# A change to a kernel

A Trainium2 kernel in raw Bass. Each change is traced through the code before it is run; then its result is given, and at the end why.

## The inputs

From the reference program:

~~~python
D_MODEL = 1024
BATCH = 1
SEQ = 256
DEPTH = 2
PLE_DIM = 256
MIX_WIDTH = D_MODEL
RET_HEAD_DIM = 128
RET_HEADS = (MIX_WIDTH // 2) // RET_HEAD_DIM
RET_WIDTH = RET_HEADS * RET_HEAD_DIM
MOBA_HEAD_DIM = 128
MOBA_HEADS = (MIX_WIDTH - RET_WIDTH) // MOBA_HEAD_DIM
MOBA_WIDTH = MOBA_HEADS * MOBA_HEAD_DIM
SPLIT_SIZES = [RET_WIDTH] * 4 + [MOBA_WIDTH] * 4
IN_WIDTH = sum(SPLIT_SIZES)
RET_CHUNK = 128
MOBA_BLOCK = 256
MOBA_TOPK = 3
MOBA_Q_CHUNK = 64
N_BUCKETS = 32
MAX_DISTANCE = 2048
ROPE_THETA = 10000.0
EPS = 1e-6
NEG_INF = -1e30
N_EVEN = (DEPTH + 1) // 2
N_ODD = DEPTH // 2
N_VRES = max(N_EVEN - 1, 0)
MIX_HALF = D_MODEL // 2
RW_WIDTH = MIX_HALF
RW_HEAD_DIM = 64
RW_HEADS = RW_WIDTH // RW_HEAD_DIM
RW_DECAY_RANK = 64
RW_ICLR_RANK = 64
RW_GATE_RANK = 128
RW_VRES_RANK = 32
RW_SHIFT_COLS = 3 * RW_WIDTH + RW_DECAY_RANK + RW_ICLR_RANK + RW_GATE_RANK
RW_LN_EPS = 64e-5
POOL_WIDTH = MIX_HALF
POOL_WINDOWS = (2, 4, 8, 16)
POOL_GROUPS = len(POOL_WINDOWS)
def setup_inputs(seed=0):
    out = dict(first_inputs(seed))
    for name, value in second_inputs(seed + 1).items():
        if name != "x":
            out[name + "_2"] = value
    return out
def setup_inputs(seed=0):
    import zlib
    import numpy as np
    out = dict(_drawn_inputs(seed))
    spreads = {}
    factors = {'ret_norm_g': 3.928,
     'q_norm_g': 8.0,
     'k_norm_g': 8.0,
     'ple_norm_g': 3.144,
     'norm_mix_g_2': 4.44,
     'norm_ffn_g_2': 4.589,
     'rw_w2_2': 5.876,
     'rw_a0_2': 5.714,
     'rw_k_k_2': 53.288,
     'rw_k_a_2': 4.792,
     'rw_ln_g_2': 59.417,
     'rw_ln_b_2': 8.0,
     'pool_scale_2': 7.602,
     'da_q_norm_2': 44.338,
     'da_k_norm_2': 21.554,
     'da_lam_q1_2': 3.786,
     'da_lam_k1_2': 4.448,
     'da_lam_q2_2': 4.761,
     'da_lam_k2_2': 3.936,
     'da_subln_2': 64.0,
     's5_a_re_2': 64.0,
     's5_a_im_2': 64.0,
     's5_log_step_2': 64.0,
     's5_b_re_2': 64.0,
     's5_b_im_2': 64.0,
     's5_c_re_2': 64.0,
     's5_c_im_2': 64.0,
     'moe_b_group_2': 8.0,
     'moe_b_expert_2': 8.0}
    for name, (base, spread) in spreads.items():
        noise = np.random.default_rng([zlib.crc32(name.encode()), seed]).standard_normal(out[name].shape)
        drawn = base * np.exp(spread * noise) if base else spread * noise
        out[name] = jnp.asarray(drawn.astype(out[name].dtype))
    for name, factor in factors.items():
        out[name] = (out[name] * factor).astype(out[name].dtype)
    return out
~~~

## The kernel

This version passes the check below. Parts that the changes do not touch are left out, as marked.

~~~python
from contextlib import ExitStack
import numpy as np
import concourse.bass as bass
from concourse import mybir
P = 128
S = 256
TT = S // P
D = 1024
KT = D // P
HALF = 512
HT = HALF // P
DEPTH = 2
# ... lines 13 to 53 left out
def shape_constants():
# ... lines 55 to 57 left out
    c["ident"] = np.eye(P)
# ... lines 59 to 122 left out
def ring_chunks():
# ... lines 124 to 132 left out
    out += [("s5_w_glu", 0, 0, HALF, HT)]
# ... lines 134 to 146 left out
class Program:
    def __init__(self, nc, A, out, wheres, ctx):
# ... lines 149 to 154 left out
        self.hT = sb("hT", [P, KT, S])
        self.mix = sb("mix", [P, SW])
        self.mixn = self.mix[:, 0:TT * D].rearrange("p (a d) -> p a d", a=TT)
        self.mixT = self.mix[:, TT * D:].rearrange("p (k t) -> p k t", k=KT)
# ... lines 159 to 163 left out
        self.ps = [self.banks[:, b * 512:(b + 1) * 512] for b in range(8)]
# ... lines 165 to 181 left out
        self.extra = [[self.arena[:, EXTRA_AT:EXTRA_AT + SW]], [self.arena[:, EXTRA_AT + SW:EXTRA_AT + 2 * SW]],
                      [self.mix[:, :]],
                      [self.hT[:, :, :].rearrange("p k t -> p (k t)"), self.arena[:, SPLIT_AT:SPLIT_AT + 2048]]]
# ... lines 185 to 218 left out
def bank2(ps):
    return ps[:, :].rearrange("p (a t) -> p a t", a=2)
def stage_norm(g, name, gain, s_gain=None):
# ... lines 222 to 225 left out
    ident = g.con("ident")
    def act(eng):
        for tt in range(TT):
# ... lines 229 to 233 left out
    def dve(eng):
# ... lines 235 to 238 left out
        for tt in range(TT):
# ... lines 240 to 242 left out
        for b in range(4):
            eng.wait_ge(s_tr, b + 1)
            dst = g.hT[:, 2 * b:2 * b + 2, :]
            if gain is None:
                eng.tensor_copy(dst, bank2(g.ps[b])).then_inc(s_hT, 1)
            else:
                col = gain[:, 2 * b:2 * b + 2].unsqueeze(2).to_broadcast([P, 2, S])
                eng.tensor_tensor(dst, bank2(g.ps[b]), col, ALU.mult).then_inc(s_hT, 1)
    def pe(eng):
        eng.wait_ge(s_xs, TT)
        for b in range(4):
            for kk in range(2):
                for tt in range(TT):
                    k = 2 * b + kk
                    ins = eng.transpose(g.ps[b][:, kk * S + tt * P:kk * S + tt * P + P],
                                        g.xs[:, tt, k * P:(k + 1) * P], ident)
# ... lines 259 to 262 left out
def stage_mixT(g, name, ks):
    s_tr, s_done = g.sem(name + "_transposed"), g.sem(name + "_mixT")
    ident = g.con("ident")
    def pe(eng):
        for b in range(len(ks) // 2):
            for kk in range(2):
                for tt in range(TT):
                    k = ks[2 * b + kk]
                    ins = eng.transpose(g.ps[b][:, kk * S + tt * P:kk * S + tt * P + P],
                                        g.mixn[:, tt, k * P:(k + 1) * P], ident)
            ins.then_inc(s_tr, 1)
    def act(eng):
        for b in range(len(ks) // 2):
            eng.wait_ge(s_tr, b + 1)
            k = ks[2 * b]
            eng.copy(g.mixT[:, k:k + 2, :], bank2(g.ps[b])).then_inc(s_done, 1)
# ... lines 279 to 285 left out
        ins = pe.matmul(bank, lhsT[:, k, tt * P:(tt + 1) * P], w[:, k, n], start=(k == 0), stop=(k == k_all - 1))
    return ins
def first_layer(g, l, c0):
    nc, A, ps = g.nc, g.A, g.ps
# ... lines 290 to 309 left out
    ident = g.con("ident")
    raw = g.mixT
    mqk = g.xs
    mqkT = g.mixT
    s_par = g.sem(n_ + "_params_landed")
    s_prj, s_ev = g.sem(n_ + "_projected"), g.sem(n_ + "_evacuated")
# ... lines 316 to 337 left out
    with nc.Block() as block:
# ... lines 339 to 348 left out
        def _(act):
            n_act(act)
            def copy_out(u):
                ch, half = IN_ORDER[u // 2], u % 2
                bank = ps[unit_bank[u]]
                act.wait_ge(s_prj, u + 1)
                if ch < 2:
                    ins = act.copy(raw[:, 4 * ch + 2 * half:4 * ch + 2 * half + 2, :], bank2(bank))
                elif ch == 2:
                    ins = act.copy(rv[:, half, :], bank[:, :])
                elif ch == 3:
                    ins = act.activation(g.mixn[:, half, 0:HALF], bank[:, :], ACT.Silu)
                elif ch < 6:
                    ins = act.copy(mqk[:, half, (ch - 4) * HALF:(ch - 3) * HALF], bank[:, :])
                elif ch == 6:
                    ins = act.copy(mv[:, half, :], bank[:, :])
                else:
                    ins = act.activation(g.mixn[:, half, HALF:D], bank[:, :], ACT.Silu)
                ins.then_inc(s_ev, 1)
# ... lines 368 to 373 left out
            for u in range(12):
                copy_out(u)
            act.wait_ge(s_mean, 1)
            act.activation(qr, qs, ACT.Sqrt).then_inc(s_root, 1)
            for b in range(4):
                act.wait_ge(s_qkt, b + 1)
                act.activation(mqkT[:, 2 * b:2 * b + 2, :], bank2(ps[b]), ACT.Copy,
                               scale=qkg[:, 2 if b < 2 else 1:3 if b < 2 else 2]).then_inc(s_qkT, 1)
            copy_out(12)
            copy_out(13)
            act.wait_ge(s_o, RH)
            for tt in range(TT):
                act.copy(tmp[:, tt * HALF:(tt + 1) * HALF], ps[6 + tt][:, :]).then_inc(s_oe, 1)
            moba_exps(0)
            copy_out(14)
            act.wait_ge(s_var, 1)
            act.activation(std, var, ACT.Sqrt).then_inc(s_std, 1)
            copy_out(15)
            for h in range(RH):
# ... lines 393 to 395 left out
                act.copy(pbT[h % 2], ps[2 + h % 2][:, 0:384]).then_inc(s_pT, 1)
        @block.vector
        def _(dve):
# ... lines 399 to 401 left out
            for b in range(4):
# ... lines 403 to 407 left out
                link(dve, dve.tensor_tensor(t2, bank2(ps[b]), con["sin"].unsqueeze(1).to_broadcast([P, 2, S]), ALU.mult))
                dve.tensor_tensor(rqk[:, two, :], t1, t2, ALU.add).then_inc(s_rotd, 1)
                dve.wait_ge(s_rotd, b + 1)
            dve.wait_ge(s_ev, 8)
# ... lines 412 to 451 left out
            dve.wait_ge(s_ev, 14)
# ... lines 453 to 455 left out
            dve.wait_ge(s_ev, 16)
# ... lines 457 to 466 left out
        def _(pe):
            def project(u):
                ch, half = IN_ORDER[u // 2], u % 2
                bank = ps[unit_bank[u]]
                w = g.chunk(pe, c0 + u // 2)
                if 4 <= u < 14:
                    pe.wait_ge(s_ev, u - 3)
                if ch < 2:
                    for hh in range(2):
                        h = 2 * half + hh
                        for k in range(KT):
                            ins = pe.matmul(bank[:, hh * S:(hh + 1) * S], w[:, k, h * P:(h + 1) * P], g.hT[:, k, :],
                                            start=(k == 0), stop=(k == KT - 1))
                else:
                    for k in range(KT):
                        ins = pe.matmul(bank[:, :], g.hT[:, k, half * P:(half + 1) * P], w[:, k, :],
                                        start=(k == 0), stop=(k == KT - 1))
                ins.then_inc(s_prj, 1)
            n_pe(pe)
            n_ready(pe)
            for u in range(6):
                project(u)
            pe.wait_ge(s_ev, 4)
            for b in range(4):
                pe.matmul(bank2(ps[b]), con["rot"], raw[:, 2 * b:2 * b + 2, :], start=True, stop=True).then_inc(s_rot, 1)
            for u in range(6, 12):
                project(u)
            pe.wait_ge(s_qkn, TT)
            pe.wait_ge(s_rotd, 4)
            for b in range(4):
                for hh in range(2):
                    for tt in range(TT):
                        j = 2 * b + hh
                        ins = pe.transpose(ps[b][:, hh * S + tt * P:hh * S + tt * P + P],
                                           mqk[:, tt, j * P:(j + 1) * P], ident)
                ins.then_inc(s_qkt, 1)
            project(12)
# ... lines 504 to 519 left out
            project(13)
            pe.wait_ge(s_ev, 12)
# ... lines 522 to 530 left out
            pe.wait_ge(s_ev, 14)
# ... lines 532 to 534 left out
            project(14)
            project(15)
            for h in range(RH):
# ... lines 538 to 540 left out
                for j in range(3):
                    ins = pe.transpose(ps[2 + h % 2][:, j * P:(j + 1) * P], pb[h % 2][:, j * P:(j + 1) * P], ident)
# ... lines 543 to 557 left out
    s_e, s_ev, s_g, s_gs, s_gu = (g.sem(n_ + k) for k in ("_e", "_e_copied", "_gate", "_gate_sigmoid", "_gate_used"))
# ... lines 559 to 562 left out
    sig = [tmp[:, 0:512], tmp[:, 512:1024]]
    with nc.Block() as block:
# ... lines 565 to 568 left out
        def _(act):
            m_act(act)
            act.wait_ge(s_pt2, 1)
            act.copy(pT, bank2(ps[0])).then_inc(s_pT2, 1)
            for j in range(4):
                act.wait_ge(s_e, j + 1)
                act.copy(e[:, j // 2, (j % 2) * 512:(j % 2 + 1) * 512], ps[j][:, :]).then_inc(s_ev, 1)
            act.wait_ge(s_ev, 4)
# ... lines 577 to 584 left out
            for j in range(4):
# ... lines 586 to 588 left out
                act.activation(sig[j % 2], ps[4 + j][:, :], ACT.Sigmoid).then_inc(s_gs, 1)
        @block.vector
        def _(dve):
# ... lines 592 to 605 left out
            for j in range(4):
# ... lines 607 to 609 left out
                g.dve_steps.link(dve, dve.tensor_tensor(e[:, tt, cols], e[:, tt, cols], sig[j % 2], ALU.mult))
                dve.tensor_tensor(g.x[:, tt, cols], g.x[:, tt, cols], e[:, tt, cols], ALU.add).then_inc(s_gu, 1)
        @block.tensor
        def _(pe):
            m_pe(pe)
            m_ready(pe)
            for j in range(4):
                ch, tt = divmod(j, 2)
                ins = project_natural(g, pe, c0 + 8 + ch, g.mixT, ps[4 + j][:, :], tt, slice(0, 512))
                ins.then_inc(s_y, 1)
            for kk in range(2):
                for tt in range(TT):
                    ins = pe.transpose(ps[0][:, kk * S + tt * P:kk * S + tt * P + P], ptok[:, tt, kk * P:(kk + 1) * P], ident)
# ... lines 623 to 627 left out
            pe.wait_ge(s_ev, 4)
# ... lines 629 to 631 left out
            for j in range(4):
                ch, tt = divmod(j, 2)
                ins = project_natural(g, pe, c0 + 11 + ch, g.hT, ps[4 + j][:, :], tt, slice(0, 512))
# ... lines 635 to 637 left out
def even_layer(g, c0):
    nc, A, ps = g.nc, g.A, g.ps
    g.at = 0
    ident = g.con("ident")
# ... lines 642 to 656 left out
    L, E, a, kk = tiles(), tiles(), tiles(), tiles()
    vn = g.take(TT * HALF).rearrange("p (a n) -> p a n", a=TT)
    gn = g.take(TT * HALF).rearrange("p (a n) -> p a n", a=TT)
    mixT_flat = g.mixT[:, :, :].rearrange("p k t -> p (k t)")
# ... lines 661 to 664 left out
    s_prj, s_ev, s_sh = g.sem("even_projected"), g.sem("even_evacuated"), g.sem("even_shifted")
# ... lines 666 to 674 left out
    dT = g.mixT[:, 0:4, :]
# ... lines 676 to 679 left out
    s_th, s_zz, s_sg, s_aa = g.sem("even_tanh"), g.sem("even_z"), g.sem("even_sigmoids"), g.sem("even_a")
# ... lines 681 to 686 left out
    with nc.Block() as block:
# ... lines 688 to 701 left out
        def _(act):
            def copy_out(u):
                bank = ps[4 + u % 4]
                act.wait_ge(s_prj, u + 1)
                if u < 7:
                    if u >= 2:
                        act.wait_ge(s_sh, u - 1)
                    ins = act.copy(ub[u % 2][:, :, 1:257], bank2(bank))
                else:
                    ins = act.copy(upool[:, u - 7, :], bank[:, :])
                ins.then_inc(s_ev, 1)
            n_act(act)
            act.wait_ge(s_z, 2)
            for u in range(7):
                copy_out(u)
            act.wait_ge(s_sh, 7)
            act.activation(dg[0:64, 0, :], dg[0:64, 0, :], ACT.Tanh).then_inc(s_th, 1)
            act.activation(dg[:, 1, :], dg[:, 1, :], ACT.Sigmoid).then_inc(s_th, 1)
            copy_out(7)
            act.wait_ge(s_zz, 1)
            for n in range(4):
                act.activation(lw[:, n, :], ps[n // 2][:, (n % 2) * S:(n % 2 + 1) * S], ACT.Sigmoid,
                               bias=w0[:, n:n + 1]).then_inc(s_sg, 1)
            act.wait_ge(s_zz, 2)
            for n in range(4):
                act.activation(a[:, n, :], ps[2 + n // 2][:, (n % 2) * S:(n % 2 + 1) * S], ACT.Sigmoid,
                               bias=a0[:, n:n + 1]).then_inc(s_aa, 1)
            copy_out(8)
            act.wait_ge(s_vt, 2)
            for tt in range(TT):
                act.copy(gn[:, tt, :], ps[4 + tt][:, :]).then_inc(s_cp, 1)
                act.copy(vn[:, tt, :], ps[6 + tt][:, :]).then_inc(s_cp, 1)
            act.wait_ge(s_ss, 2)
            for i in range(2):
                act.activation(tmp[:, 2 * i:2 * i + 2, :], bank2(ps[i]), ACT.Sqrt).then_inc(s_rt, 1)
# ... lines 737 to 743 left out
            for q in range(2):
                act.wait_ge(s_pd, q + 1)
                act.copy(dT[:, 2 * q:2 * q + 2, :], bank2(ps[4 + q])).then_inc(s_pdc, 1)
            for q in range(4):
                act.wait_ge(s_py, q // 2 + 1)
                act.activation(g.mixT[:, 4 + q, :], ps[6 + q // 2][:, (q % 2) * S:(q % 2 + 1) * S], ACT.Copy,
                               scale=pscale[:, q:q + 1]).then_inc(s_pyc, 1)
            for b in range(4):
                act.wait_ge(s_kt, b + 1)
                tt = b % 2
                act.copy(xsn[:, tt, (b // 2) * HALF:(b // 2 + 1) * HALF], ps[b][:, :]).then_inc(s_kc, 1)
            act.wait_ge(s_bo, 1)
            g.act_steps.link(act, act.copy(bonus, ps[4][:, 0:16]))
        @block.vector
        def _(dve):
# ... lines 759 to 762 left out
            for u in range(7):
                dve.wait_ge(s_ev, u + 1)
# ... lines 765 to 779 left out
            link(dve, dve.tensor_tensor(kk, k, bc(k_k), ALU.mult))
            dve.tensor_tensor(tmp, kk, kk, ALU.mult).then_inc(s_sq, 1)
            link(dve, dve.tensor_scalar(one_ka, k_a, -1.0, 1.0, ALU.mult, ALU.add))
            dve.wait_ge(s_sg, 4)
# ... lines 784 to 791 left out
            link(dve, dve.tensor_tensor(kk, kk, tmp, ALU.mult))
# ... lines 793 to 798 left out
            link(dve, dve.tensor_tensor(a, a, kk, ALU.mult))
# ... lines 800 to 802 left out
            dve.scalar_tensor_tensor(out=flat(kk), in0=flat(kk), scalar=-1.0, in1=flat(E), op0=ALU.mult, op1=ALU.mult)\
# ... lines 804 to 809 left out
        def _(pe):
            def project(u):
                bank = ps[4 + u % 4]
                ch = u // 2 if u < 6 else (3 if u == 6 else 4)
                w = g.chunk(pe, c0 + ch)
                if u >= 4:
                    pe.wait_ge(s_ev, u - 3)
                if u < 7:
                    for i in range(2):
                        n = (2 * (u % 2) + i if u < 6 else i) * P
                        for kt in range(KT):
                            ins = pe.matmul(bank[:, i * S:(i + 1) * S], w[:, kt, n:n + P], g.hT[:, kt, :],
                                            start=(kt == 0), stop=(kt == KT - 1))
                else:
                    ins = project_natural(g, pe, c0 + ch, g.hT, bank[:, :], u - 7, slice(0, 512))
                ins.then_inc(s_prj, 1)
            n_pe(pe)
            n_ready(pe)
            for u in range(8):
                project(u)
# ... lines 830 to 838 left out
            project(8)
            pe.wait_ge(s_ev, 8)
            for tt in range(TT):
                for n in range(4):
                    pe.transpose(ps[6 + tt][:, n * P:(n + 1) * P], v[:, n, tt * P:(tt + 1) * P], ident)
            pe.wait_ge(s_ev, 9)
# ... lines 845 to 847 left out
            pe.wait_ge(s_sg, 4)
            for i in range(2):
                pe.matmul(bank2(ps[i]), g.con("head64"), tmp[:, 2 * i:2 * i + 2, :], start=True, stop=True).then_inc(s_ss, 1)
# ... lines 851 to 871 left out
            for b in range(4):
# ... lines 873 to 877 left out
                for n in range(4):
                    ins = pe.transpose(ps[b][:, n * P:(n + 1) * P], src[:, n, tt * P:(tt + 1) * P], ident)
# ... lines 880 to 888 left out
    TTr = g.hT[:, :, :].rearrange("p k t -> p (k t)").rearrange("p (a h t) -> p a h t", a=TT, h=8)
# ... lines 890 to 898 left out
    with nc.Block() as block:
        @block.scalar
        def _(act):
            for tt in range(TT):
                for q in range(2):
                    act.wait_ge(s_AV, 2 * tt + q + 1)
                    act.copy((AkV, y0)[q][:, tt, :], ps[q][:, :]).then_inc(s_AVc, 1)
                for q in range(2):
                    act.wait_ge(s_T0, 2 * tt + q + 1)
                    act.copy(four(T, q), b4(ps[2 + q])).then_inc(s_T0c, 1)
                for lev in range(1, 6):
                    for q in range(2):
                        act.wait_ge(s_Z, 10 * tt + 2 * (lev - 1) + q + 1)
                        act.copy(four(Z, q), b4(ps[q])).then_inc(s_Zc, 1)
        @block.vector
        def _(dve):
            link = g.dve_steps.link
            for tt in range(TT):
# ... lines 917 to 925 left out
                for q in range(2):
                    link(dve, dve.tensor_tensor(four(TTr[:, tt], q), four(Aab, q), mask4(con["lev0"]), ALU.mult))
                    dve.tensor_tensor(four(TTr[:, tt], q), four(TTr[:, tt], q), mask4(ident), ALU.add).then_inc(s_off, 1)
# ... lines 929 to 942 left out
        def _(pe):
            for tt in range(TT):
                tk = slice(tt * P, (tt + 1) * P)
                for j in range(8):
                    left, right = ((a, kk), (k, kk), (a, r), (k, r))[j // 2]
# ... lines 948 to 962 left out
                for q in range(2):
                    pe.wait_ge(s_off, 12 * tt + q + 1)
                    for i in range(4):
                        ins = pe.transpose(ps[2 + q][:, i * P:(i + 1) * P], TTr[:, tt, 4 * q + i, :], ident)
# ... lines 967 to 1001 left out
    with nc.Block() as block:
        @block.scalar
        def _(act):
            for c in range(4):
                q0 = 64 * (c % 2)
                act.wait_ge(s_U, c + 1)
                act.copy(U[q0:q0 + 64, c // 2, :], ps[2][q0:q0 + 64, :]).then_inc(s_Uc, 1)
# ... lines 1009 to 1060 left out
        def _(pe):
# ... lines 1062 to 1073 left out
            for c in range(4):
# ... lines 1075 to 1079 left out
                for h in range(8):
                    p0 = 64 * (h % 2)
                    ins = pe.matmul(ps[h % 2][q0:q0 + 64, (h // 2) * 64:(h // 2 + 1) * 64], kk[p0:p0 + 64, h // 2, tk],
# ... lines 1083 to 1108 left out
def output_projection(g, name, c0, natural, ly):
    nc, A, ps = g.nc, g.A, g.ps
# ... lines 1111 to 1114 left out
    with nc.Block() as block:
# ... lines 1116 to 1142 left out
        def _(pe):
            m_pe(pe)
            m_ready(pe)
            for j in range(4):
                ch, tt = divmod(j, 2)
                project_natural(g, pe, c0 + ch, g.mixT, ps[4 + j][:, :], tt, slice(0, 512)).then_inc(s_y, 1)
# ... lines 1149 to 1154 left out
class S5:
    def __init__(self, g, name):
# ... lines 1157 to 1160 left out
        self.gcol, self.dcol = g.take(KT), g.take(HT)
# ... lines 1162 to 1165 left out
        self.B = g.take(SW).rearrange("p (d r a s) -> p d r a s", d=STEP, r=2, a=HT)
# ... lines 1167 to 1170 left out
        self.K = g.take(HALF).rearrange("p (a d c) -> p a d c", a=HT, d=STEP)
        names = ("t0", "th", "kk", "tmp", "turn", "sn", "cs", "rho", "rho_step", "lr", "li", "fr", "fi", "inv", "sq")
# ... lines 1173 to 1178 left out
        self.temps = g.hT[:, :, :].rearrange("p k t -> p (k t)")
        self.lam = g.small[:, 420:428]
        self.half_pi = g.small[:, 428:429]
def s5_parameters(g, s_free):
# ... lines 1183 to 1199 left out
    def exps(act):
        act.wait_ge(g.odd_par_landed, 16)
        act.activation(v.step, v.step, ACT.Exp).then_inc(s_step, 1)
        act.activation(v.row_step, v.row_step, ACT.Exp).then_inc(s_step, 1)
        act.wait_ge(s_lm, 1)
        g.act_steps.mark(act.activation(v.lam[:, 2:4], v.lam[:, 0:2], ACT.Exp))
# ... lines 1206 to 1222 left out
    def of_pool(pool):
        link, mark = g.pool_steps.link, g.pool_steps.mark
        TT, TS = pool.tensor_tensor, pool.tensor_scalar
        def turned(re, im, step, t0, th, kk, tmp, turn):
            link(pool, TT(th, im, step, ALU.mult))
            link(pool, TT(t0, re, step, ALU.mult))
            link(pool, TS(kk, th, 1.0 / TWO_PI, None, ALU.mult))
            link(pool, TS(kk, kk, MAGIC, None, ALU.add))
            link(pool, TS(kk, kk, MAGIC, None, ALU.subtract))
            for part in (PI_A, PI_B):
                link(pool, TS(tmp, kk, part, None, ALU.mult))
# ... lines 1234 to 1241 left out
        turned(v.a_re, v.a_im, v.step, *(col[k] for k in ("t0", "th", "kk", "tmp", "turn")))
# ... lines 1243 to 1255 left out
        mark(TT(v.K[:, :, 0, :], v.con["eye32"].unsqueeze(1).to_broadcast([P, HT, 32]),
                v.dcol.unsqueeze(2).to_broadcast([P, HT, 32]), ALU.mult))
# ... lines 1258 to 1262 left out
        for out, (p1, p2), op in (("fr", (v.a_re, v.a_im), ALU.add), ("fi", (v.a_im, v.a_re), ALU.subtract)):
            mark(TT(col["kk"], col["t0"], p1, ALU.mult))
            link(pool, TT(col["tmp"], col["li"], p2, ALU.mult))
            if op == ALU.add:
                link(pool, TT(col[out], col["kk"], col["tmp"], ALU.add))
            else:
                link(pool, TT(col[out], col["tmp"], col["kk"], ALU.subtract))
# ... lines 1270 to 1273 left out
            br, bi = (flat(v.B[:, d - 1, r]) for r in range(2))
            mark(TT(ta, br, v.row_re, ALU.mult))
            mark(TT(tb, bi, v.row_im, ALU.mult))
            mark(TT(tc, br, v.row_im, ALU.mult))
            link(pool, TT(td, bi, v.row_re, ALU.mult))
            mark(TT(flat(v.B[:, d, 0]), ta, tb, ALU.subtract))
            link(pool, TT(flat(v.B[:, d, 1]), tc, td, ALU.add))
        by_q = lambda c: c.unsqueeze(2).to_broadcast([P, NPAIR, 2 * SC])
        q4 = lambda ap: ap.rearrange("p (q c) -> p q c", q=NPAIR)
        cr, ci = v.C[0][:, 0], v.C[0][:, 1]
        mark(TT(q4(ta), cr, by_q(col["fr"]), ALU.mult))
        mark(TT(q4(tb), ci, by_q(col["fi"]), ALU.mult))
        mark(TT(q4(tc), ci, by_q(col["fr"]), ALU.mult))
        link(pool, TT(q4(td), cr, by_q(col["fi"]), ALU.mult))
        mark(TT(cr, q4(ta), q4(tb), ALU.subtract))
        link(pool, TT(ci, q4(tc), q4(td), ALU.add))
        link(pool, TS(ci, ci, -1.0, None, ALU.mult))
        for d in range(1, STEP + 1):
            cr, ci = v.C[d - 1][:, 0], v.C[d - 1][:, 1]
            mark(TT(q4(ta), cr, by_q(col["lr"]), ALU.mult))
            mark(TT(q4(tb), ci, by_q(col["li"]), ALU.mult))
            mark(TT(q4(tc), ci, by_q(col["lr"]), ALU.mult))
            link(pool, TT(q4(td), cr, by_q(col["li"]), ALU.mult))
            mark(TT(v.C[d][:, 0], q4(ta), q4(tb), ALU.add))
            link(pool, TT(v.C[d][:, 1], q4(tc), q4(td), ALU.subtract))
    return of_pool, exps, constants, tables, of_vector
def odd_layer(g, c0):
    nc, A, ps, v = g.nc, g.A, g.ps, g.s5
    ident = g.con("ident")
    DH = 64
    NM = 2 * HT
    scale = DH ** -0.5
    con, qkg, subln, lam = v.con, v.qkg, v.subln, v.lam
    sm = g.small
    g.at = ODD_SMALL
    work = g.take(4 * 1024)
    quad = [work[:, 1024 * i:1024 * (i + 1)] for i in range(4)]
    xc, xsn = quad[2], quad[3]
    W3 = 3 * P
    pb = [work[:, i * 2 * W3:(i + 1) * 2 * W3].rearrange("p (m n) -> p m n", m=2) for i in range(2)]
    attn = [work[:, 1536 + i * W3:1536 + (i + 1) * W3] for i in range(2)]
    attnT = [work[:, 2304 + i * W3:2304 + (i + 1) * W3] for i in range(2)]
    osb = work[:, 3072:4096]
    osq = g.arena[:, SPLIT_AT:SPLIT_AT + 1024]
# ... lines 1318 to 1324 stand in the diff
    mx, rowsum, cf = (sm[:, 288 + 16 * i:304 + 16 * i] for i in range(3))
    pmax = sm[:, 336:340]
    oss, omean, oroot, orstd = (sm[:, 352 + 8 * i:360 + 8 * i] for i in range(4))
    s_prj, s_ev = g.sem("odd_projected"), g.sem("odd_evacuated")
    s_Kp, s_K = g.sem("s5_K_products"), g.sem("s5_K")
    n_act, n_dve, n_pe, n_ready = stage_norm(g, "odd_in", v.gcol, g.odd_par_landed)
    s_bu, s_bur, s_x, s_y = g.sem("s5_Bu"), g.sem("s5_Bu_read"), g.sem("s5_states"), g.sem("s5_y")
    s_ge, s_gl, s_sg, s_z = g.sem("s5_gelu"), g.sem("s5_glu"), g.sem("s5_glu_sigmoid"), g.sem("s5_out")
    s_ms, s_rt = g.sem("qk_mean"), g.sem("qk_root")
    s_qk, s_qt, s_qT = g.sem("qk_rotated"), g.sem("qk_transposed"), g.sem("qkT")
    s_sc, s_mk, s_p, s_at = g.sem("da_scores"), g.sem("da_masked"), g.sem("da_p"), g.sem("da_attn")
    s_tr, s_trc, s_o, s_oe = g.sem("da_attn_transposed"), g.sem("da_attnT"), g.sem("da_out"), g.sem("da_out_copied")
    s_om, s_or, s_on = g.sem("da_out_mean"), g.sem("da_out_root"), g.sem("da_out_normed")
# ... lines 1338 to 1344 stand in the diff
    x_re, x_im = quad[1], quad[0]
    with nc.Block() as block:
        @block.sync
        def _(sp):
            g.send(sp, c0 + 7)
            first, second = g.moe_landed[1][0:2]
            ring, extra = moe_ring(g, c0 + 7), g.extra
            def weights(pair, j, dst, sem):
                sp.dma_start(dst, A["moe_weights"][1, pair, j]).then_inc(sem[j], 16)
            sp.wait_ge(s_prj, 5)
            weights(0, 0, ring[0], first)
            sp.wait_ge(s_prj, 6)
            weights(0, 1, ring[1], first)
            sp.wait_ge(s_y, HT)
            weights(1, 1, extra[1][0], second)
            sp.wait_ge(s_prj, 8)
            weights(0, 2, ring[2], first)
            sp.wait_ge(s_gl, 2)
            weights(0, 3, ring[3], first)
            sp.wait_ge(s_sc, HT)
            weights(1, 0, extra[0][0], second)
            sp.wait_ge(s_on, TT)
            sp.dma_start(moe_params(g), A["moe_par"][1]).then_inc(g.moe_par_landed[1], 16)
            sp.wait_ge(s_w, 2)
            weights(0, 4, ring[4], first)
            sp.wait_ge(s_w, 4)
            weights(0, 5, ring[5], first)
            weights(1, 2, extra[2][0], second)
        @block.scalar
        def _(act):
            def copy_out(j):
                bank = ps[UNIT_BANK[j]]
                act.wait_ge(s_prj, j + 1)
                if j < 2:
                    ins = act.copy(uT[:, 2 * j:2 * j + 2].rearrange("p a j k -> p a k j"),
                                   bank.rearrange("p (a k j) -> p a k j", a=2, j=STEP))
                elif j < 6:
                    tt, ch = divmod(j - 2, 2)
                    ins = act.copy(qk[:, tt, ch * HALF:(ch + 1) * HALF], bank)
                else:
                    ins = act.copy(vn[:, j - 6, :], bank)
                ins.then_inc(s_ev, 1)
            def exps(h):
                act.wait_ge(s_mk, h + 1)
                for m in range(2):
                    for tt in range(TT):
                        j = 4 * h + 2 * m + tt
                        act.activation(pb[h % 2][:, m, segs[tt]], pb[h % 2][:, m, segs[tt]], ACT.Exp, bias=mx[:, j:j + 1],
                                       scale=scale, accum_out=rowsum[:, j:j + 1]).then_inc(s_p, 1)
            n_act(act)
            for j in range(6):
                copy_out(j)
            act.wait_ge(s_ms, 1)
            act.activation(root, msq, ACT.Sqrt).then_inc(s_rt, 1)
            for a in range(HT):
# ... lines 1400 to 1416 stand in the diff
            act.wait_ge(s_o, HT)
            for tt in range(TT):
                act.copy(osb[:, tt * HALF:(tt + 1) * HALF], ps[6 + tt]).then_inc(s_oe, 1)
            act.wait_ge(s_om, 1)
            act.activation(oroot, omean, ACT.Sqrt).then_inc(s_or, 1)
            for b in range(2):
                act.wait_ge(s_mt, b + 1)
                act.copy(g.mixT[:, 2 * b:2 * b + 2, :], bank2(ps[4 + b])).then_inc(s_mT, 1)
        @block.vector
        def _(dve):
            link, mark = g.dve_steps.link, g.dve_steps.mark
            TT_ = dve.tensor_tensor
            n_dve(dve)
            link(dve, TT_(lam[:, 4:5], lam[:, 3:4], lam[:, 2:3], ALU.subtract))
            link(dve, dve.tensor_scalar(lam[:, 5:6], lam[:, 4:5], -LAM_INIT, None, ALU.add))
            mark(dve.tensor_scalar(subln, subln, 1.0 - LAM_INIT, None, ALU.mult))
            dve.wait_ge(s_Kp, 1)
            K = v.K.rearrange("p a d c -> p (a d c)")
            TT_(K, K, ps[4], ALU.add).then_inc(s_K, 1)
            dve.wait_ge(s_bu, 1)
            b_re, b_im, cos, sin = bu[:, :, 0, :], bu[:, :, 1, :], t4(v.cos), t4(v.sin)
            mark(TT_(t4(quad[0]), b_re, cos, ALU.mult))
            mark(TT_(t4(quad[1]), b_im, sin, ALU.mult))
            mark(TT_(t4(quad[2]), b_im, cos, ALU.mult))
            TT_(t4(quad[3]), b_re, sin, ALU.mult).then_inc(s_bur, 1)
            g.dve_steps.wait(dve)
            mark(TT_(quad[0], quad[0], quad[1], ALU.add))
            dve.wait_ge(s_bur, 1)
            mark(TT_(quad[2], quad[2], quad[3], ALU.subtract))
            g.dve_steps.wait(dve)
            mark(dve.tensor_tensor_scan(quad[0], v.rho, quad[0], 0.0, ALU.mult, ALU.add))
            link(dve, dve.tensor_tensor_scan(quad[2], v.rho, quad[2], 0.0, ALU.mult, ALU.add))
            mark(TT_(quad[1], quad[0], v.cos, ALU.mult))
            mark(TT_(quad[3], quad[2], v.sin, ALU.mult))
            mark(TT_(quad[0], quad[0], v.sin, ALU.mult))
            mark(TT_(quad[2], quad[2], v.cos, ALU.mult))
            g.dve_steps.wait(dve)
            TT_(x_re, quad[1], quad[3], ALU.subtract).then_inc(s_x, 1)
            TT_(x_im, quad[0], quad[2], ALU.add).then_inc(s_x, 1)
            dve.wait_ge(s_x, 2)
            for tt in range(TT):
                dve.wait_ge(s_ev, 2 * tt + 4)
                link(dve, TT_(xc, qk[:, tt, :], qk[:, tt, :], ALU.mult))
# ... lines 1460 to 1463 left out
            for tt in range(TT):
                w = qk[:, tt, :].rearrange("p (g e) -> p g e", e=DH)
# ... lines 1466 to 1471 left out
                vh = qk[:, tt, :].rearrange("p (g e) -> p g e", e=32)
# ... lines 1473 to 1475 left out
                dst, c_, s_ = halves(qk[:, tt, :]), halves(xc), halves(xsn)
# ... lines 1477 to 1479 left out
            def masked(h):
                dve.wait_ge(s_sc, h + 1)
                if h == 0:
                    dve.wait_ge(s_y, HT)
# ... lines 1484 to 1492 left out
                dve.tensor_scalar(mx[:, 4 * h:4 * h + 4], pmax, -scale, None, ALU.mult).then_inc(s_mk, 1)
                dve.wait_ge(s_mk, h + 1)
            masked(0)
            for h in range(HT):
                if h + 1 < HT:
                    masked(h + 1)
                if h == 1:
                    for q in range(2):
                        dve.wait_ge(s_sg, q + 1)
                        TT_(g.mixT[:, 4 + 2 * q:6 + 2 * q, :], zT[:, 2 * q:2 * q + 2, :], sig[:, 2 * q:2 * q + 2, :],
# ... lines 1503 to 1528 left out
            link(dve, TT_(o8, o8, orstd.unsqueeze(2).to_broadcast([P, 2 * HT, P]), ALU.mult))
            dve.wait_ge(s_z, 2)
            for tt in range(TT):
                TT_(g.mixn[:, tt, 0:HALF].rearrange("p (g e) -> p g e", e=P), o8[:, HT * tt:HT * tt + HT, :],
                    subln.unsqueeze(1).to_broadcast([P, HT, P]), ALU.mult).then_inc(s_on, 1)
# ... lines 1534 to 1540 left out
        def _(pe):
            for a in range(HT):
# ... lines 1543 to 1549 left out
            n_ready(pe)
            def project(j):
                bank = ps[UNIT_BANK[j]]
                if j < 2:
                    w = g.chunk(pe, c0)
                    for i in range(2):
                        n = (2 * j + i) * P
                        for k in range(KT):
                            ins = pe.matmul(bank[:, i * S:(i + 1) * S], w[:, k, n:n + P], g.hT[:, k, :],
                                            start=(k == 0), stop=(k == KT - 1))
                else:
                    ch, tt = (3, j - 6) if j >= 6 else (1 + j % 2, (j - 2) // 2)
                    ins = project_natural(g, pe, c0 + ch, g.hT, bank, tt, slice(0, 512))
                ins.then_inc(s_prj, 1)
            for j in range(3):
                project(j)
            for a in range(HT):
                pe.wait_ge(s_ev, a // 2 + 1)
                for r in range(2):
                    for j in range(STEP):
                        for i in range(4):
                            w = slice(32 * i, 32 * i + 32)
                            ins = pe.matmul(ps[i][:, r * S + a * NK:r * S + (a + 1) * NK], v.B[w, STEP - 1 - j, r, a, :],
                                            uT[w, a, j, :], start=(j == 0), stop=(j == STEP - 1), tile_position=(32 * i, 0))
            ins.then_inc(s_bu, 1)
            pe.wait_ge(s_K, 1)
            project(3)
            project(4)
            pe.wait_ge(s_ev, 2)
            project(5)
            pe.wait_ge(s_x, 2)
            pe.wait_ge(s_bur, 1)
            for a in range(HT):
                for d in range(STEP):
                    for i in range(4):
                        w = slice(32 * i, 32 * i + 32)
                        pe.matmul(ps[a][w, d * NK:S], v.K[w, a, d, :],
                                  uT[w, a, 0:STEP - d, :].rearrange("p j k -> p (j k)"), start=(d == 0), stop=False,
                                  tile_position=(32 * i, 32 * i))
                for d in range(STEP):
                    for r in range(2):
                        for i in range(4):
                            q = 4 * i + a
                            ins = pe.matmul(ps[a][32 * i:32 * i + 32, d * NK + 1:(d + 1) * NK], v.C[d + 1][:, r, q, :],
# ... lines 1594 to 1606 stand in the diff
                    pe.wait_ge(s_mk, h - 1)
                for m in range(2):
                    r = slice(DH * m, DH * m + DH)
                    bank = ps[2 * (h % 2) + m]
# ... lines 1611 to 1630 stand in the diff
                for k in ks:
                    ins = pe.matmul(ps[j], g.mixT[:, k, tt * P:(tt + 1) * P], w[:, k, :], start=(k == 4), stop=(k == 3))
                return ins
            pe.wait_ge(s_ev, 8)
            pe.wait_ge(s_sg, 2)
# ... lines 1636 to 1645 stand in the diff
                for j in range(3):
                    ins = pe.transpose(ps[4 + h % 2][:, j * P:(j + 1) * P], attn[h % 2][:, j * P:(j + 1) * P], ident)
                ins.then_inc(s_tr, 1)
                if h + 2 < HT:
                    scores(h + 2)
                pe.wait_ge(s_trc, h + 1)
                hs = slice(h * P, (h + 1) * P)
                w = attnT[h % 2]
# ... lines 1654 to 1659 stand in the diff
                for kk in range(2):
                    for tt in range(TT):
                        k = 2 * b + kk
                        ins = pe.transpose(ps[4 + b][:, kk * S + tt * P:kk * S + tt * P + P],
                                           g.mixn[:, tt, k * P:(k + 1) * P], ident)
                ins.then_inc(s_mt, 1)
            pe.wait_ge(s_mT, 2)
            for j in range(4):
                out_part(j, (0, 1, 2, 3)).then_inc(s_w, 1)
    g.end_phase()
    return c0 + 7
def moe_layer(g, ly, c0):
    nc, A, ps = g.nc, g.A, g.ps
    n_ = f"moe{ly}_"
    g.at = MOE_AT
    ident = g.con("ident")
    gcol = g.take(KT)
    sil_hid = g.take(2 * HID)
    sil, hid = sil_hid[:, 0:HID], sil_hid[:, HID:]
    at = g.at
    g.at = MOE_AT + KT
    wr = g.take(KT * 36).rearrange("p (k n) -> p k n", n=36)
    brow = g.take(36)
    lg = g.take(TT * 36).rearrange("p (a n) -> p a n", a=TT)
    ge = lambda: g.take(TT * NE).rearrange("p (a n) -> p a n", a=TT)
    e1, oh1, oh2, w1, sel = (ge() for _ in range(5))
    oh4 = g.take(TT * NG).rearrange("p (a n) -> p a n", a=TT)
    g4 = g.take(TT * NG).rearrange("p (a n) -> p a n", a=TT)
    v4 = g.take(TT * NG).rearrange("p (a n) -> p a n", a=TT)
    assert g.at <= at
    g.at = at
    gate, rankm = ge(), ge()
    Pm = g.take(TT * 2 * CAP).rearrange("p (a e j) -> p a e j", a=TT, e=2)
    Pg = g.take(TT * 4 * CAP).rearrange("p (a h e j) -> p a h e j", a=TT, h=2, e=2)
    PT = g.take(S)
    xg = g.take(KT * 2 * CAP).rearrange("p (k j) -> p k j", k=KT)
    hidT = g.take(4 * 2 * CAP).rearrange("p (f j) -> p f j", f=4)
    y = g.take(512)
    zeros = y
    closer = g.small[:, 400:401]
    assert g.at == MOE_AT + MOE_SIZE
    sm = g.small
    c2 = lambda at: sm[:, at:at + 2]
# ... lines 1703 to 1709 left out
    with nc.Block() as block:
# ... lines 1711 to 1779 left out
        def _(pe):
# ... lines 1781 to 1783 left out
            for tt in range(TT):
                for k in range(KT):
                    ins = pe.matmul(ps[4 + tt][:, 0:36], g.hT[:, k, tt * P:(tt + 1) * P], wr[:, k, :],
# ... lines 1787 to 1818 left out
    with nc.Block() as block:
# ... lines 1820 to 1867 left out
        def _(act):
            def of_pair(n):
# ... lines 1870 to 1872 left out
                act.copy(hidT, b_t[:, 0:8 * CAP].rearrange("p (f j) -> p f j", f=4)).then_inc(s_hc, 1)
                act.wait_ge(s_Pt, n + 2)
                act.copy(PT, b_t[:, S:2 * S]).then_inc(s_PTc, 1)
                act.wait_ge(s_dn, n + 1)
                act.copy(y, b_dn[:, :]).then_inc(s_yc, 1)
# ... lines 1878 to 1927 left out
        def _(pe):
# ... lines 1929 to 1957 left out
            def of_pair(n, group, m):
# ... lines 1959 to 1963 left out
                for f in range(4):
                    turn = pe.matmul if f == 0 else pe.transpose
                    ins = turn(b_t[:, f * 2 * CAP:(f + 1) * 2 * CAP], hid[0:2 * CAP, f * P:(f + 1) * P],
                               ident[0:2 * CAP, 0:2 * CAP])
# ... lines 1968 to 1970 left out
                for tt in range(TT):
                    ins = pe.transpose(b_t[:, S + tt * P:S + (tt + 1) * P], Pg[:, tt].rearrange("p h e j -> p (h e j)"), ident)
# ... lines 1973 to 1988 left out
            for b in range(4):
                pe.matmul(ps[b][:, 0:1], ident, closer, start=False, stop=True).then_inc(s_fin, 1)
# ... lines 1991 to 2001 left out
def setup(g):
    nc, A, ps = g.nc, g.A, g.ps
# ... lines 2004 to 2013 left out
    with nc.Block() as block:
# ... lines 2015 to 2035 left out
        def _(act):
            for h in range(4):
                act.wait_ge(s_r, h + 1)
                act.copy(rows[:, h, :], ps[h][:, 0:511]).then_inc(s_rc, 1)
# ... lines 2040 to 2061 left out
def laid_out(inputs):
# ... lines 2063 to 2095 left out
    by_tile = lambda v: v.reshape(HT, 4, P)
# ... lines 2097 to 2099 left out
    b = np.zeros((HT, 4, 2, SC, 2, 2, SP_), np.float32)
    c = np.zeros((2, SP_, 2, 4, HT, 2, SC), np.float32)
    bT = np.zeros((2, SP_, 2, 4, HT, 2, SC), np.float32)
    for ri, (kb, kc) in enumerate((("s5_b_re_2", "s5_c_re_2"), ("s5_b_im_2", "s5_c_im_2"))):
        vb = a[kb][0].reshape(HT, 4, 2, SP_, SC)
        vc = a[kc][0].reshape(HT, 4, 2, SC, SP_)
# ... lines 2106 to 2109 left out
    r["s5_b"] = b.transpose(1, 2, 3, 4, 0, 5, 6).reshape(P, 2, HT, P)
# ... lines 2111 to 2135 left out
~~~

## The check

Each version is built for the chip and then run in the instruction-level simulator with its race detector on. The run must end, and the outputs must be finite and agree with the reference within bounds. A version can fail by a data race, a semaphore race, a deadlock, NaN or inf, wrong values, a read of memory that it has not written, or a refusal by the build. The simulator fills memory that was never written with NaN and refuses most reads of bytes that still belong to an earlier tile.

## Change 1, to the kernel above

~~~diff
--- before.py
+++ after.py
@@ -1318,7 +1318,7 @@
     vn = g.arena[:, SPLIT_AT + 1024:SPLIT_AT + 2048].rearrange("p (a n) -> p a n", a=TT)
     uT = g.mix[:, 3072:4096].rearrange("p (a j k) -> p a j k", a=HT, j=STEP)
     zT = g.mixT[:, 0:4, :]
-    sig = g.hT[:, 0:4, :]
+    sig = g.mixT[:, 4:8, :]
     qk, qkT = g.xs, None
     qkT = g.arena[:, EXTRA_AT:EXTRA_AT + 2048].rearrange("p (h t) -> p h t", h=2 * HT)
     ss, msq, root, rstd = (sm[:, 160 + 32 * i:192 + 32 * i] for i in range(4))
@@ -1338,7 +1338,8 @@
     s_mt, s_mT, s_w, s_add = g.sem("odd_mix_transposed"), g.sem("odd_mixT"), g.sem("odd_out_y"), g.sem("odd_out_x")
     segs = (slice(0, P), slice(P, W3))
     g.free_when[c0] = (s_prj, 2)
-    UNIT_BANK = (5, 6, 7, 4, 5, 6, 4, 5)
+    UNIT_BANK = (5, 6, 7, 4, 5, 6, 7, 5)
+    GLU_BANK = (4, 6)
     bu = g.banks[:, 0:2048].rearrange("p (i r c) -> p i r c", i=4, r=2)
     t4 = lambda ap: ap.rearrange("p (i c) -> p i c", i=4)
     states = lambda ap: ap.rearrange("p (q k) -> p q k", k=NK)
@@ -1400,17 +1401,18 @@
                 act.wait_ge(s_y, a + 1)
                 act.activation(zT[:, a, :].rearrange("p (k j) -> p j k", j=STEP),
                                ps[a][:, 0:S].rearrange("p (j k) -> p j k", j=STEP), ACT.Gelu_apprx_tanh).then_inc(s_ge, 1)
+            copy_out(6)
             for b in range(4):
                 act.wait_ge(s_qt, b + 1)
-                act.copy(qkT[:, 2 * b:2 * b + 2, :], bank2(ps[4 + b])).then_inc(s_qT, 1)
+                act.copy(qkT[:, 2 * b:2 * b + 2, :], bank2(ps[b])).then_inc(s_qT, 1)
             exps(0)
-            copy_out(6)
-            copy_out(7)
+            exps(1)
             for q in range(2):
                 act.wait_ge(s_gl, q + 1)
-                act.activation(sig[:, 2 * q:2 * q + 2, :], bank2(ps[6 + q]), ACT.Sigmoid).then_inc(s_sg, 1)
+                act.activation(sig[:, 2 * q:2 * q + 2, :], bank2(ps[GLU_BANK[q]]), ACT.Sigmoid).then_inc(s_sg, 1)
+            copy_out(7)
             for h in range(HT):
-                if h + 1 < HT:
+                if 2 <= h + 1 < HT:
                     exps(h + 1)
                 act.wait_ge(s_tr, h + 1)
                 act.copy(attnT[h % 2], ps[4 + h % 2][:, 0:W3]).then_inc(s_trc, 1)
@@ -1594,13 +1596,15 @@
                                             states((x_re, x_im)[r])[:, q, 0:NK - 1], start=False,
                                             stop=(d == STEP - 1 and r == 1), tile_position=(0, 32 * i))
                 ins.then_inc(s_y, 1)
+            pe.wait_ge(s_ev, 3)
+            project(6)
             pe.wait_ge(s_qk, 4)
             for b in range(4):
-                pe.wait_ge(s_ev, 6)
+                pe.wait_ge(s_ge, b + 1)
                 for kk in range(2):
                     for tt in range(TT):
                         j = 2 * b + kk
-                        ins = pe.transpose(ps[4 + b][:, kk * S + tt * P:kk * S + tt * P + P], qk[:, tt, j * P:(j + 1) * P], ident)
+                        ins = pe.transpose(ps[b][:, kk * S + tt * P:kk * S + tt * P + P], qk[:, tt, j * P:(j + 1) * P], ident)
                 ins.then_inc(s_qt, 1)
             def scores(h):
                 if h >= 2:
@@ -1611,20 +1615,21 @@
                     pe.matmul(bank[:, 0:P], qkT[r, h, 0:P], qkT[r, HT + h, 0:P], start=True, stop=True)
                     ins = pe.matmul(bank[:, P:W3], qkT[r, h, P:S], qkT[r, HT + h, :], start=True, stop=True)
                 ins.then_inc(s_sc, 1)
-            pe.wait_ge(s_ge, HT)
-            pe.wait_ge(s_qT, 4)
-            scores(0)
-            scores(1)
-            project(6)
-            project(7)
             w_glu = g.chunk(pe, c0 + 4)
             for q in range(2):
+                pe.wait_ge(s_ev, (4, 6)[q])
                 for i in range(2):
                     n = (2 * q + i) * P
                     for k in range(HT):
-                        ins = pe.matmul(ps[6 + q][:, i * S:(i + 1) * S], w_glu[:, k, n:n + P], zT[:, k, :],
+                        ins = pe.matmul(ps[GLU_BANK[q]][:, i * S:(i + 1) * S], w_glu[:, k, n:n + P], zT[:, k, :],
                                         start=(k == 0), stop=(k == HT - 1))
                 ins.then_inc(s_gl, 1)
+                if q == 0:
+                    pe.wait_ge(s_qT, 4)
+                    scores(0)
+                    scores(1)
+            pe.wait_ge(s_ev, 5)
+            project(7)
             def out_part(j, ks):
                 ch, tt = divmod(j, 2)
                 w = g.chunk(pe, c0 + 5 + ch)
@@ -1636,10 +1641,8 @@
             for h in range(HT):
                 if h == 2:
                     pe.wait_ge(s_z, 2)
-                if h >= 2:
-                    pe.wait_ge(s_mk, h + 1)
-                    for j in range(2):
-                        out_part(2 * (h - 2) + j, (4, 5, 6, 7))
+                    pe.wait_ge(s_mk, 3)
+                    out_part(0, (4, 5, 6, 7))
                 pe.wait_ge(s_at, h + 1)
                 if h >= 2:
                     pe.wait_ge(s_trc, h - 1)
@@ -1654,6 +1657,9 @@
                 pe.matmul(ps[6][:, hs], w[:, 0:P], vn[:, 0, hs], start=True, stop=True)
                 pe.matmul(ps[7][:, hs], w[:, P:S], vn[:, 0, hs], start=True, stop=False)
                 pe.matmul(ps[7][:, hs], w[:, S:W3], vn[:, 1, hs], start=False, stop=True).then_inc(s_o, 1)
+            pe.wait_ge(s_mk, HT)
+            for j in range(1, 4):
+                out_part(j, (4, 5, 6, 7))
             pe.wait_ge(s_trc, HT)
             pe.wait_ge(s_on, TT)
             for b in range(2):
~~~

### Trace

Step 1. The hunks in order.
- `sig` moves from `hT[:, 0:4]` to `mixT[:, 4:8]`.
- Unit 6 moves from bank 4 to bank 7; `GLU_BANK = (4, 6)` replaces banks 6 and 7.
- ACT: `copy_out(6)` moves ahead of the qkT copies. Those copies read `ps[b]`. `exps(1)` comes before the sigmoids, `copy_out(7)` after them, and the loop skips `exps(1)`.
- PE: `project(6)` moves before the qk transposes. The transposes go to banks 0 to 3 behind `s_ge`.
- PE: the GLU is split around scores 0 and 1, with `s_ev` waits; `project(7)` follows. The waits `s_ge >= HT` and `s_ev >= 6` are removed.
- PE: at h == 2 only `out_part(0)` remains.
- PE: `out_part(1..3)` run after the loop behind `s_mk >= HT`.

Step 2. `sig` bytes. `mixT` is `mix[:, 2048:4096]`, 8 slices of 256, so slices 4 to 7 are `mix[:, 3072:4096]`, exactly `uT`. Does a sigmoid overwrite `uT` while PE still reads it? The last uT readers are the K matmuls before `s_y`. ACT waited for `s_y` 4 in its gelu loop before any sigmoid, so those reads have completed. `zT` is slices 0 to 3, disjoint from `sig`.

Step 3. The z product. DVE writes `g.mixT[:, 4 + 2q:6 + 2q]` from `zT` times `sig[:, 2q:2q+2]`. Input and output are now the same fp32 elements in the same order, an exact in-place operation, behind `s_sg >= q + 1`. Slices for q = 0 (4,5) and q = 1 (6,7) are disjoint, so no partial overlap occurs. The late `project(7)` reads `hT`, which printed code in this block no longer overwrites; with the old `sig` it would have raced.

Step 4. Banks of the projections. Units 0 to 7 use 5,6,7,4,5,6,7,5. Unit 3 in bank 4 follows `s_K`. Unit 4 in bank 5 follows `s_ev >= 2`, reached at a = 2 of the Bu loop. Unit 5 in bank 6 follows `s_ev` 2. Unit 6 in bank 7 needs unit 2 copied: `pe.wait_ge(s_ev, 3)`. Unit 7 in bank 5 needs unit 4 copied: `pe.wait_ge(s_ev, 5)`. ACT still copies in order 0..7 and PE still projects in order 0..7, so `s_ev` n and `s_prj` n keep their meaning.

Step 5. Transposes into banks 0 to 3. Bank b last held y, read by gelu a = b. The wait is `s_ge >= b + 1`: 1 at b = 0, 4 at b = 3. DVE's Bu reads of those banks ended before `s_bur`, awaited earlier. Is `qk` complete? The removed `s_ev >= 6` is covered by `s_qk >= 4`, since DVE waits for `s_ev` 4 and 6 before rotating. ACT reads bank b only after `s_qt` b + 1 while PE writes b + 1, a different bank. These are fp32 transposes over all 512 columns, as in banks 4 to 7 before.

Step 6. GLU. q = 0 writes bank 4: unit 3 copied at `s_ev` 4. q = 1 writes bank 6: unit 5 copied at `s_ev` 6. `zT` needs all four gelus; the removed `s_ge >= HT` stands again as the b = 3 wait. The loop body keeps start at k == 0 and stop at k == 3, two halves of a bank one after another, each complete before the next begins.

Step 7. Scores. Scores 0 writes banks 0 and 1, scores 1 banks 2 and 3, both after `s_qT >= 4`, so all ACT reads of the transposes are over. Scores 2 waits for `s_mk` 1 and scores 3 for `s_mk` 2, as before.

Step 8. Attention banks. Transposes use 4 and 5, outputs 6 and 7. Bank 4 was last read by sigmoid 0 and bank 6 by sigmoid 1, closed by `s_sg >= 2`. Bank 5 was read by copy 7 and bank 7 by copy 6, closed by `s_ev >= 8`. Both waits stand before the loop.

Step 9. Can the new ACT order block? `copy_out(6)` needs `s_prj` 7; PE reaches it needing only `s_ev` 3 and y. y needs `s_x` from DVE, which does not wait for gelu. The rotation needs `s_rt`, issued by ACT before its gelus. `exps(0)` and `exps(1)` need `s_mk` 1 and 2; DVE runs `masked(0)` then immediately `masked(1)`, needing `s_sc` 1, 2 and `s_y` 4. PE issues both scores before GLU q = 1. The sigmoids then get `s_gl` 1 and 2, and copy 7 gets `s_prj` 8. PE's `s_ev` 8 and `s_sg` 2 waits are met.

Step 10. Loop trips. ACT h = 0 runs no exps, waits `s_tr` 1; h = 1 runs `exps(2)` needing `s_mk` 3; h = 2 runs `exps(3)` needing `s_mk` 4; h = 3 none. Each exps occurs once, keeping the order of `s_p`. `masked(2)` at DVE h = 1 needs `s_sc` 3, issued in PE h = 0; `masked(3)` needs `s_sc` 4 from PE h = 1. `exps(1)` touches `pb[1]`, separate from `pb[0]`, and precedes no new writer. No cycle appears.

Step 11. `out_part`. At h = 2, `s_z` 2 and `s_mk` 3 free bank 0 after scores 2. After the loop `s_mk` 4 frees banks 1, 2 and 3. ps[0] stays open with `start=(k == 4)` until part (0,1,2,3); nothing else starts in bank 0 meanwhile. Does the move let MoE weights overwrite chunks c0+5 or c0+6? `s_w` 2 and 4 still come from the final parts, which follow on PE.

Step 12. Ring. Sync waits for `s_prj` 8, then `s_gl` 2. These now arrive in reverse, which a ≥ wait permits. Chunk c0+3 is protected until `s_prj` 8, c0+4 until `s_gl` 2. The body of `g.chunk` is left out; interleaved calls for c0+1 and c0+2 already occur, and c0+3, c0+4, c0+3 asks for the same kind of repeat.

Step 13. Earlier `vn[0]` write. It lands at `arena[SPLIT_AT+1024:SPLIT_AT+1536]`, possibly during the DVE rotation. The printed rotation names use `xc`, `xsn` and `qk` elsewhere; `osq` is the other half of SPLIT. All S5 matmul reads ended at `s_y` 4. The rotation lines and table placement are left out, so this stays open but no printed line shows a conflict.

Step 14. Weighing. No fault emerges from the printed lines. The riskiest access is the sigmoid write over `uT`, closed by ACT's `s_y` waits; the bank reuse is closed by `s_ge >= b + 1`, `s_qT >= 4`, `s_ev` and `s_sg >= 2`. The residual risk is the earlier `vn` write. The forecast is a pass.

Verdict before the run: it passes the check (chance of passing: 88 in 100).

### Result

The version passed the check. It also gave the right result on a Trainium2 chip.

## Why change 1 passed

A near version failed with a data race:

~~~text
RaceCondition: Single-core race (core 0)
WRITE(hT) without proper synchronization with prior op READ(hT) which is PE instruction #3194, but this WRITE is only synchronized with PE instructions through #3185.
Prior Instruction I-5210 :  PE Matmult wait:S[weights_landed_2]>=112 out=[dt.float32@banks_set+2560:[[4096, 128], [1, 512]]] in=[dt.float32@weight_ring_set+8192:[[24576, 128], [1, 512]], dt.float32@hT_set+128:[[2048, 128], [1, 128]]] start_tensor_calc=True stop_tensor_calc=False tile_size=(128, 128) tile_position=(0, 0) 
[cut]
~~~

From that version to this one:

~~~diff
--- before.py
+++ after.py
@@ -1319,5 +1319,5 @@
     uT = g.mix[:, 3072:4096].rearrange("p (a j k) -> p a j k", a=HT, j=STEP)
     zT = g.mixT[:, 0:4, :]
-    sig = g.hT[:, 0:4, :]
+    sig = g.mixT[:, 4:8, :]
     qk, qkT = g.xs, None
     qkT = g.arena[:, EXTRA_AT:EXTRA_AT + 2048].rearrange("p (h t) -> p h t", h=2 * HT)
~~~

The easiest place to break is `sig`. The change issues `project(7)` after both GLU halves, while ACT's first sigmoid is ordered behind `s_gl` 1 and, through `exps(1)`, `s_mk` 2 and so `s_sc` 2. Neither covers `project(7)`, which reads all eight slices of `g.hT`. `copy_out(7)`, the ACT step that waits for `s_prj` 8, comes after the sigmoids. The line that keeps this right is `sig = g.mixT[:, 4:8, :]`.

The near version differs only by `sig = g.hT[:, 0:4, :]`. Its message names a PE read of `hT_set+128` into `banks_set+2560`, which is bank 5, half 1. Unit 4 has that shape too, but PE issued it before GLU; the unordered one is the k = 0 matmul of `project(7)`. The writer is not printed. It is likely the q = 0 sigmoid: eight GLU matmuls stand between the last score matmul and `project(7)`, which fits #3185 and #3194. Before the change `project(7)` preceded GLU, so `s_gl` covered it. The rule comes from the message: a write must be synchronized with the earlier read.

The new bytes, `mix[:, 3072:4096]`, are `uT`. Its last PE readers precede `s_y` 4, which ACT awaits in the gelu loop. DVE's product then works in place, after `s_sg`.

The trace in hindsight. The forecast was right. Step 3 decided it, with step 2: it said that `project(7)` reads `hT` late and that "with the old `sig` it would have raced", which the near run confirms. Step 2 closed the new overlap with `uT` by `s_y`. Step 12 rested on the left-out body of `g.chunk`, and step 13 left the earlier `vn[0]` write open because rotation lines and table placement are not printed. The pass settles both for the checker: the repeated chunk order is accepted and no conflict with `vn` was reported. The chip run gave the right result, which by itself does not prove every order.

To carry over. When a projection is moved behind the semaphore that releases a later writer on another engine, check whether that writer's output shares the projection's input buffer, and check the last readers of any buffer it is moved onto.
